# Second half of the attention output weights prefetched into "act" tiles among the last head's filler units

A Trainium2 kernel in Tile, reviewed for correctness before it was run.

## The reference

~~~python
import math
import jax, jax.numpy as jnp
from jax import lax
import numpy as np
D_MODEL = 1024
BATCH = 1
SEQ = 1024
DEPTH = 2
CHUNK = 64
N_MIXERS = 3
ALPHA = (2.0 * DEPTH) ** 0.25
BETA = (8.0 * DEPTH) ** -0.25
LN_EPS = 1e-5
RMS_EPS = 1e-6
SC_WIDTH = 3
MLA_HEADS = 8
QK_NOPE = 128
QK_ROPE = 64
V_HEAD = 128
Q_LORA = 3 * D_MODEL // 8
KV_LORA = D_MODEL // 4
ROPE_THETA = 10000.0
Q_BLOCK = 128
CONF_WIDTH = 31
D_FF = 4 * D_MODEL
N_A = len(range(0, DEPTH, N_MIXERS))
N_B = len(range(1, DEPTH, N_MIXERS))
N_C = len(range(2, DEPTH, N_MIXERS))
kernel_name = "hybrid_chunk_causal_deepnorm_trunk"
def _layer_norm(x, g, b):
    xf = x.astype(jnp.float32)
    mu = jnp.mean(xf, axis=-1, keepdims=True)
    var = jnp.mean(jnp.square(xf - mu), axis=-1, keepdims=True)
    y = (xf - mu) * lax.rsqrt(var + LN_EPS) * g.astype(jnp.float32) + b.astype(jnp.float32)
    return y.astype(x.dtype)
def _rms_norm(x, g):
    xf = x.astype(jnp.float32)
    y = xf * lax.rsqrt(jnp.mean(jnp.square(xf), axis=-1, keepdims=True) + RMS_EPS) * g.astype(jnp.float32)
    return y.astype(x.dtype)
def _causal_dwconv(x, w):
    k_width, c = w.shape
    return lax.conv_general_dilated(
        x, w[:, None, :].astype(x.dtype), window_strides=(1,), padding=[(k_width - 1, 0)],
        dimension_numbers=("NWC", "WIO", "NWC"), feature_group_count=c)
def _rope(x, cos, sin):
    x1, x2 = jnp.split(x, 2, axis=-1)
    c = cos[None, :, None, :].astype(x.dtype)
    s = sin[None, :, None, :].astype(x.dtype)
    return jnp.concatenate([x1 * c - x2 * s, x1 * s + x2 * c], axis=-1)
def _short_conv_mixer(x, w_in, conv_w, w_out):
    b_gate, c_gate, h = jnp.split(x @ w_in, 3, axis=-1)
    return (b_gate * _causal_dwconv(c_gate * h, conv_w)) @ w_out
def _mla_mixer(x, w_dq, g_q, w_uq, w_dkv, g_kv, w_uk, w_uv, w_o):
    bsz, seq, _ = x.shape
    pos = jnp.arange(seq, dtype=jnp.float32)
    inv_freq = ROPE_THETA ** (-jnp.arange(0, QK_ROPE, 2, dtype=jnp.float32) / QK_ROPE)
    ang = pos[:, None] * inv_freq[None, :]
    cos, sin = jnp.cos(ang), jnp.sin(ang)
    cq = _rms_norm(x @ w_dq, g_q)
    q = (cq @ w_uq).reshape(bsz, seq, MLA_HEADS, QK_NOPE + QK_ROPE)
    q_nope, q_pe = q[..., :QK_NOPE], _rope(q[..., QK_NOPE:], cos, sin)
    ckv_full = x @ w_dkv
    ckv = _rms_norm(ckv_full[..., :KV_LORA], g_kv)
    k_pe = _rope(ckv_full[..., None, KV_LORA:], cos, sin)[:, :, 0, :]
    k_nope = jnp.einsum("bsc,chd->bshd", ckv, w_uk)
    v = jnp.einsum("bsc,chd->bshd", ckv, w_uv)
    scale = (QK_NOPE + QK_ROPE) ** -0.5
    n_blk = seq // Q_BLOCK
    qn_b = q_nope.reshape(bsz, n_blk, Q_BLOCK, MLA_HEADS, QK_NOPE).transpose(1, 0, 2, 3, 4)
    qp_b = q_pe.reshape(bsz, n_blk, Q_BLOCK, MLA_HEADS, QK_ROPE).transpose(1, 0, 2, 3, 4)
    k_chunk = jnp.arange(seq) // CHUNK
    def block(args):
        qn, qp, blk = args
        s = (jnp.einsum("bqhd,bkhd->bhqk", qn, k_nope)
             + jnp.einsum("bqhd,bkd->bhqk", qp, k_pe)).astype(jnp.float32) * scale
        q_chunk = (blk * Q_BLOCK + jnp.arange(Q_BLOCK)) // CHUNK
        allowed = k_chunk[None, :] <= q_chunk[:, None]
        p = jax.nn.softmax(jnp.where(allowed[None, None], s, -jnp.inf), axis=-1).astype(v.dtype)
        return jnp.einsum("bhqk,bkhd->bqhd", p, v)
    o = lax.map(block, (qn_b, qp_b, jnp.arange(n_blk)))
    o = o.transpose(1, 0, 2, 3, 4).reshape(bsz, seq, MLA_HEADS * V_HEAD)
    return o @ w_o
def _conformer_conv_mixer(x, w_pw1, b_pw1, dw_w, dw_b, norm_g, norm_b, w_pw2, b_pw2):
    a, gate = jnp.split(x @ w_pw1 + b_pw1, 2, axis=-1)
    h = a * jax.nn.sigmoid(gate)
    h = _causal_dwconv(h, dw_w) + dw_b
    h = jax.nn.silu(_layer_norm(h, norm_g, norm_b))
    return h @ w_pw2 + b_pw2
def _sq_relu_mlp(x, w1, w2):
    return jnp.square(jax.nn.relu(x @ w1)) @ w2
def _normal(k, shape, fan_in, scale=1.0):
    return jax.random.normal(k, shape, jnp.float32) * (scale * fan_in ** -0.5)
def setup_inputs(seed: int = 0) -> dict:
    key = jax.random.key(seed)
    ks = iter(jax.random.split(key, 40))
    D = D_MODEL
    gain = lambda shape: 1.0 + 0.02 * jax.random.normal(next(ks), shape, jnp.float32)
    bias = lambda shape: 0.02 * jax.random.normal(next(ks), shape, jnp.float32)
    return {
        "x": jax.random.normal(next(ks), (BATCH, SEQ, D), jnp.float32),
        "sc_w_in": _normal(next(ks), (N_A, D, 3 * D), D),
        "sc_conv_w": _normal(next(ks), (N_A, SC_WIDTH, D), SC_WIDTH),
        "sc_w_out": _normal(next(ks), (N_A, D, D), D, BETA),
        "mla_w_dq": _normal(next(ks), (N_B, D, Q_LORA), D),
        "mla_g_q": gain((N_B, Q_LORA)),
        "mla_w_uq": _normal(next(ks), (N_B, Q_LORA, MLA_HEADS * (QK_NOPE + QK_ROPE)), Q_LORA),
        "mla_w_dkv": _normal(next(ks), (N_B, D, KV_LORA + QK_ROPE), D),
        "mla_g_kv": gain((N_B, KV_LORA)),
        "mla_w_uk": _normal(next(ks), (N_B, KV_LORA, MLA_HEADS, QK_NOPE), KV_LORA),
        "mla_w_uv": _normal(next(ks), (N_B, KV_LORA, MLA_HEADS, V_HEAD), KV_LORA, BETA),
        "mla_w_o": _normal(next(ks), (N_B, MLA_HEADS * V_HEAD, D), MLA_HEADS * V_HEAD, BETA),
        "cf_w_pw1": _normal(next(ks), (N_C, D, 2 * D), D),
        "cf_b_pw1": bias((N_C, 2 * D)),
        "cf_dw_w": _normal(next(ks), (N_C, CONF_WIDTH, D), CONF_WIDTH),
        "cf_dw_b": bias((N_C, D)),
        "cf_norm_g": gain((N_C, D)),
        "cf_norm_b": bias((N_C, D)),
        "cf_w_pw2": _normal(next(ks), (N_C, D, D), D, BETA),
        "cf_b_pw2": bias((N_C, D)),
        "ff_w1": _normal(next(ks), (DEPTH, D, D_FF), D, BETA),
        "ff_w2": _normal(next(ks), (DEPTH, D_FF, D), D_FF, BETA),
        "ln_mix_g": gain((DEPTH, D)),
        "ln_mix_b": bias((DEPTH, D)),
        "ln_ff_g": gain((DEPTH, D)),
        "ln_ff_b": bias((DEPTH, D)),
    }
def reference(x, sc_w_in, sc_conv_w, sc_w_out,
              mla_w_dq, mla_g_q, mla_w_uq, mla_w_dkv, mla_g_kv, mla_w_uk, mla_w_uv, mla_w_o,
              cf_w_pw1, cf_b_pw1, cf_dw_w, cf_dw_b, cf_norm_g, cf_norm_b, cf_w_pw2, cf_b_pw2,
              ff_w1, ff_w2, ln_mix_g, ln_mix_b, ln_ff_g, ln_ff_b):
    for i in range(DEPTH):
        m, j = i % N_MIXERS, i // N_MIXERS
        if m == 0:
            y = _short_conv_mixer(x, sc_w_in[j], sc_conv_w[j], sc_w_out[j])
        elif m == 1:
            y = _mla_mixer(x, mla_w_dq[j], mla_g_q[j], mla_w_uq[j], mla_w_dkv[j], mla_g_kv[j],
                           mla_w_uk[j], mla_w_uv[j], mla_w_o[j])
        else:
            y = _conformer_conv_mixer(x, cf_w_pw1[j], cf_b_pw1[j], cf_dw_w[j], cf_dw_b[j],
                                      cf_norm_g[j], cf_norm_b[j], cf_w_pw2[j], cf_b_pw2[j])
        x = _layer_norm(ALPHA * x + y, ln_mix_g[i], ln_mix_b[i])
        x = _layer_norm(ALPHA * x + _sq_relu_mlp(x, ff_w1[i], ff_w2[i]), ln_ff_g[i], ln_ff_b[i])
    return x
_drawn_inputs = setup_inputs
def setup_inputs(seed=0):
    import zlib
    import numpy as np
    out = dict(_drawn_inputs(seed))
    spreads = {}
    factors = {'mla_w_dq': 3.478,
     'mla_g_q': 8.0,
     'mla_w_uq': 3.49,
     'mla_w_dkv': 2.8,
     'mla_g_kv': 8.0,
     'mla_w_uk': 3.812}
    for name, (base, spread) in spreads.items():
        noise = np.random.default_rng([zlib.crc32(name.encode()), seed]).standard_normal(out[name].shape)
        drawn = base * np.exp(spread * noise) if base else spread * noise
        out[name] = __import__('jax').numpy.asarray(drawn.astype(out[name].dtype))
    for name, factor in factors.items():
        out[name] = (out[name] * factor).astype(out[name].dtype)
    return out
~~~

## The kernel before

This version passed the check below.

Parts that the change does not touch are left out, as marked.

~~~python
import concourse.bass as bass
import concourse.tile as tile
from concourse import mybir
from concourse.masks import make_identity
from concourse._compat import with_exitstack
F32 = mybir.dt.float32
F32R = mybir.dt.float32r
AF = mybir.ActivationFunctionType
ALU = mybir.AluOpType
AX = mybir.AxisListType
P = 128
T = 1024
D = 1024
NT = T // P
NK = D // P
HB = 512
HEADS = 8
DEPTH = 2
ALPHA = (2.0 * DEPTH) ** 0.25
LN_EPS = 1e-5
RMS_EPS = 1e-6
Q_LORA = 384
KV_LORA = 256
DFF = 4096
NF = DFF // P
SCALE = (128 + 64) ** -0.5
NEG = -3.0e38
GV_LN = 0
GV_CONV = 48
GV_GQ = 72
GV_GKV = 75
GV_N = 77
@with_exitstack
def trunk_kernel(ctx, tc, x, xT, w_sci, w_sco, w_lat, w_qk, w_rv, w_o, w_f1, w_f2, gvec, grow, rope, out):
    nc = tc.nc
    sb = ctx.enter_context(tc.tile_pool(name="sb", bufs=1))
    banks = []
    nb = [8]
    def psum(name):
        return tc.tile_pool(name=name, bufs=1, space=bass.MemoryType.PSUM, reuse_waits="tile")
    dr = ctx.enter_context(tc.tile_pool(name="dr", bufs=1, space=bass.MemoryType.DRAM))
    work = []
    def stage_pool(name):
        pool = tc.tile_pool(name=name, bufs=1, reuse_waits="tile")
        work.append(pool.__enter__())
        return pool
    NACT = 34
    def act1(dtype=F32R):
        return sb.tile([P, 2 * HB], dtype, tag="act", bufs=NACT, name="act")
    def act():
        t = act1()
        return t[:, 0:HB], t[:, HB:2 * HB]
    def tmp(w=T):
        return work[-1].tile([P, w], F32, tag="tmp", bufs=4, name="tmp")
    def row(w=HB):
        return work[-1].tile([P, w], F32, tag="row", bufs=4, name="row")
    def stat(w=8):
        return sb.tile([P, w], F32, tag="stat", bufs=10, name="stat")
    def xrt():
        return act1(F32)
    def psA():
        return banks[-1].tile([P, T], F32, tag="pA", bufs=2, name="pA")
    def psB():
        return banks[-1].tile([P, HB], F32, tag="pB", bufs=nb[0], name="pB")
    def split(src, hi, lo):
        nc.scalar.copy(hi, src)
        nc.vector.tensor_tensor(lo, src, hi.bitcast(F32), op=ALU.subtract)
    def wpair():
        t = work[-1].tile([P, 2 * T], F32R, tag="w", bufs=5, name="w")
        return t[:, 0:T], t[:, T:2 * T]
    def hbt():
        return work[-1].tile([P, HB], F32, tag="half", bufs=19, name="half")
    def fp1():
        return work[-1].tile([P, 2 * HB], F32R, tag="fp", bufs=8, name="fp")
# ... lines 75 to 77 left out
    def piece(src, w=T):
        wh, wl = wpair()
        for a in range(0, w, HB):
            b = min(w, a + HB)
            raw = work[-1].tile([P, HB], F32, tag="raw", bufs=2, name="raw")
            nc.sync.dma_start(raw[:, 0:b - a], src[:, a:b])
            split(raw[:, 0:b - a], wh[:, a:b], wl[:, a:b])
        return wh, wl
    def mm3(ps, lhs, rhs, first, last, go_on=False):
        (lh, ll), (rh, rl) = lhs, rhs
        nc.tensor.matmul(ps, lh, rh, start=first, stop=False, skip_group_check=go_on)
        nc.tensor.matmul(ps, lh, rl, start=False, stop=False, skip_group_check=go_on)
        nc.tensor.matmul(ps, ll, rh, start=False, stop=last, skip_group_check=go_on)
    def cols(pr, a, b):
        return pr[0][:, a:b], pr[1][:, a:b]
    ident = sb.tile([P, P], F32, name="ident")
    make_identity(nc, ident)
    ones = sb.tile([P, 1], F32, name="ones")
    nc.vector.memset(ones, 1.0)
    gv = sb.tile([P, GV_N], F32, name="gv")
    nc.gpsimd.dma_start(gv, gvec)
    eps = sb.tile([P, 1], F32, name="eps")
# ... lines 100 to 105 left out
    def token_out(t, lhs, wps, xr, first):
        n = len(lhs)
        c = slice((t % 4) * P, (t % 4 + 1) * P)
        for d in range(2):
# ... lines 110 to 123 left out
    def ln_half(xr, s, d):
        st = s[:, 0:12].rearrange("p (a b) -> p a b", a=2)
        nc.vector.bn_stats(st[:, d], xr[:, d * HB:(d + 1) * HB])
    def ln_stats(xr, s=None, d=0):
        cols = (0, 1) if s is None else (d,)
        s = stat(24) if s is None else s
        st = s[:, 0:12].rearrange("p (a b) -> p a b", a=2)
        for d in cols:
            nc.vector.bn_stats(st[:, d], xr[:, d * HB:(d + 1) * HB])
        mv = s[:, 12:14]
        nc.vector.bn_aggr(mv, st)
        var, r, t = mv[:, 1:2], s[:, 14:15], s[:, 15:16]
        nc.scalar.activation(t, var, AF.Sqrt, bias=eps)
# ... lines 137 to 144 left out
    def ln_T(l, half, k, xrs, y, cut):
# ... lines 146 to 152 left out
        h, lo = act()
        split(y, h, lo)
        return h, lo
    def ln_rows(l, new=row):
        gr = []
        for i in range(2):
            for d in range(2):
                r = new()
                nc.gpsimd.dma_start(r, grow[2 * l + i:2 * l + i + 1, d * HB:(d + 1) * HB].broadcast_to([P, HB]))
                gr.append(r)
        return gr
    def ln_affine(xr, gr, engs):
# ... lines 165 to 168 left out
    class Stage:
# ... lines 170 to 174 left out
        def pump(self, n):
            for _ in range(min(n, len(self.todo))):
                self.todo.pop(0)()
        def add_T(self, l, half, xrs, order=range(NK)):
            def mk(k):
                def f():
                    if self.keep:
                        if self.y[k] is None:
                            self.y[k] = act1(F32)
                        y = self.y[k][:, half * HB:(half + 1) * HB]
                    else:
                        y = act1(F32)[:, 0:HB]
                    self.xt[half][k] = ln_T(l, half, k, xrs, y, not (self.keep and half and k < 4))
                return f
            self.todo += [mk(k) for k in order]
    def last_chunk(l, lhs_of, wps, xrs, first, zs):
        st = Stage(True)
        for t in range(NT):
            token_out(t, lhs_of(t), wps, xrs[t], first)
            ln_z(xrs[t])
            nc.gpsimd.dma_start(zs[t * P:(t + 1) * P], xrs[t])
            if t == 3:
                st.add_T(l, 0, xrs)
            if t > 3:
                st.pump(4)
        st.add_T(l, 1, xrs, (4, 0, 5, 1, 6, 2, 7, 3))
        return st
    NPAIR = NF // 2
    LEAD = 4
# ... lines 204 to 209 left out
    def lead_sums(l, p, ws, after):
        r = [act1(F32), act1(F32)]
        s1 = act1(F32)[:, 0:HB]
        for i in range(2):
            nc.vector.tensor_copy(r[i][:, 0:1], after)
# ... lines 215 to 219 left out
    AHEAD = 6
    AHEAD2 = 4
    def ffn(l, lnl, st, zs, xa, hs, ws, out_l, finish, early=None):
        xc = {1: st.xt[0][0:4], 2: st.xt[0][4:8]}
        raw = {}
        s1w = {}
        held = {}
        def load(p):
            raw[p] = [act1(F32) for _ in range(1 if p < LEAD else 2)]
            for i, r in enumerate(raw[p]):
                nc.sync.dma_start(r, w_f1[l, p + NPAIR * i])
        def sums(p):
            s1w[p] = hbt()
            weight_sums(raw[p], s1w[p])
        def fetch(p, k):
            if k == 3:
                raw[p] = [act1(F32), None]
                nc.sync.dma_start(raw[p][0], ws[p][:, 0:T])
            else:
                raw[p][1] = act1(F32)
                nc.sync.dma_start(raw[p][1][:, 0:HB], ws[p][:, T:T + HB])
                nc.sync.dma_start(raw[p][1][:, HB:T], w_f1[l, p + NPAIR, :, HB:T])
                s1w[p] = hbt()
                nc.sync.dma_start(s1w[p], ws[p][:, T + HB:2 * T])
        def operand(p, k):
            src = s1w[p] if k == 5 else raw[p][k in (4, 7)]
            if k != 5:
                src = src[:, 0:HB] if k in (1, 6, 7) else src[:, HB:T]
            wh, wl = fpair()
            split(src, wh, wl)
            return wh, wl
        seq = [(p, k) for p in range(LEAD) for k in (1, 2)] + [(p, 3) for p in range(LEAD)]
        seq += [(p, k) for p in range(LEAD) for k in (6, 7, 5, 4)]
        seq += [(p, k) for p in range(LEAD, NPAIR) for k in (1, 2, 6, 7, 5, 3, 4)]
        ready = {}
        def ahead(n):
            while seq and len(ready) < n:
                p, k = seq.pop(0)
                if p not in raw:
                    load(p)
                if p < LEAD and k in (3, 6):
# ... lines 261 to 264 left out
            if not seq:
                ahead2(AHEAD - len(ready))
        chores = []
        def chore(k):
            while len(xc.get(k, ())) < 4:
                chores.pop(0)()
        def product(p, k):
# ... lines 272 to 286 left out
        def rest(p):
# ... lines 288 to 323 left out
            h4 = hbt()
            split(a22, h4.bitcast(F32R), a22.bitcast(F32R))
            for i, a in enumerate((h4, a22)):
                nc.sync.dma_start(hs[4, p][:, i], a)
            for k, a in ((1, a11), (5, s1), (6, s2), (7, s3), (2, a12), (3, s4)):
                (nc.sync if p < NPAIR - 1 else nc.gpsimd).dma_start(hs[k, p], a)
        def block(k, j):
            return {11: st.y[j][:, 0:HB], 12: st.y[j][:, HB:T],
                    21: st.y[j + 4][:, 0:HB], 22: st.y[j + 4][:, HB:T]}[k]
        def combine(j):
            add(block(12, j), block(22, j), block(12, j), ALU.subtract)
            add(block(11, j), block(12, j), block(11, j))
        def cut(k, b, j):
            h, lo = act()
            split(block(b, j), h, lo)
            xc.setdefault(k, []).append((h, lo))
        def diff(k, b, j):
            a = (22, 11) if k == 5 else (11, 21)
# ... lines 342 to 348 left out
        for p, n in enumerate((4, 4, 0, 0)):
            begin(p)
            st.pump(n)
            if p:
                for _ in range(2 if p < 3 else 4):
                    chores.pop(0)()
        st.pump(len(st.todo))
        xc[3] = st.xt[1][4:8]
        for p in range(LEAD):
            held[p][2] = hbt()
# ... lines 359 to 365 left out
        def part(d, p):
            if p // 2 not in d:
                d[p // 2] = act1(F32)
            return d[p // 2][:, (p % 2) * HB:(p % 2 + 1) * HB]
        def left(p, js):
            n = len(js) * P
            t = fp1()
            t = t.rearrange("p (a b) -> p a b", a=2)[:, :, 0:n]
            nc.sync.dma_start(t.bitcast(F32), hs[4, p][:, :, js[0] * P:js[0] * P + n])
            return t[:, 0], t[:, 1]
        def second(k, p):
# ... lines 377 to 379 left out
            if k != 4:
                hr = hbt()
                nc.sync.dma_start(hr, hs[k, p])
                hh, hl = act()
                split(hr, hh, hl)
            w = hbt() if k == 2 else part(tb if k in (3, 7) else ta, p)
            if k in (1, 2, 3):
                nc.sync.dma_start(w, block2(*{1: (0, 0), 2: (1, 0), 3: (1, 1)}[k]))
            wp = act() if k == 4 else fpair()
            split(w, *wp)
            if k in (2, 5, 6, 3):
                v = hbt()
                nc.sync.dma_start(v, block2(*{2: (0, 1), 5: (1, 1), 6: (1, 0), 3: (0, 1)}[k]))
                t = part(tb if k == 3 else ta, p)
                nc.vector.tensor_tensor(t, *((t, v) if k == 3 else (v, t)), op=ALU.subtract)
            return hh, hl, wp
        def ahead2(n):
            while seq2 and len(ready2) < n:
                ready2[seq2[0]] = second(*seq2[0])
                seq2.pop(0)
        xrs = []
        gr = []
        def affine(t):
            if not gr:
                gr.extend(ln_rows(lnl, hbt))
            xr = xrt()
            nc.sync.dma_start(xr, zs[t * P:(t + 1) * P])
            ln_affine(xr, gr, (nc.gpsimd, nc.gpsimd))
            nc.sync.dma_start(xa[t * P:(t + 1) * P], xr)
        def residual(t):
            xr = xrt()
            nc.sync.dma_start(xr, xa[t * P:(t + 1) * P])
            xrs.append(xr)
        for p in range(NPAIR):
            if p >= LEAD:
# ... lines 415 to 417 left out
            rest(p)
        st2 = Stage(False)
        quad = {1: (0, 0), 2: (0, 0), 5: (1, 1), 6: (0, 1), 3: (0, 1), 7: (1, 1), 4: (1, 0)}
        early_s = {}
# ... lines 422 to 432 left out
        X = Y = None
        for k in order2[:-1]:
            if k == 1:
                X = [psB() for _ in range(4)]
            elif k in (2, 5):
                Y = [psB() for _ in range(4)]
# ... lines 439 to 457 left out
            if k == 3:
                Y = pss = None
                post += [lambda j=j: finish(j, xrs, early_s[j], 1) for j in range(4)]
                if out_l is not None:
                    post.append(lambda: st2.add_T(out_l, 0, xrs))
        passes = ((0, 1), (2,), (3,))
        todo = [(js, p) for js in passes for p in range(NPAIR)]
        lefts, wps = {}, {}
        for js in passes:
            for p in range(NPAIR):
                if js == passes[0]:
                    ahead2(AHEAD2)
                    wps[p] = ready2.pop((4, p))[2]
                while todo and len(lefts) < (3 if len(wps) < 8 else 7):
                    lefts[todo[0]] = left(todo[0][1], todo[0][0])
                    todo.pop(0)
                hh, hl = lefts.pop((js, p))
                for i, j in enumerate(js):
                    c = slice(i * P, (i + 1) * P)
                    mm3(X[j], (hh[:, c], hl[:, c]), wps[p], False, p == NPAIR - 1, True)
                if p % 4 == 1:
                    st2.pump(1)
# ... lines 480 to 492 left out
    scope = psum("p0")
    banks.append(scope.__enter__())
    stage = stage_pool("s0")
    xa = dr.tile([T, D], F32, name="xa")
    zs = [dr.tile([T, D], F32, name="z%d" % i) for i in range(2)]
    hs = {(k, p): dr.tile([P, 2, HB], F32, name="h%d_%d" % (k, p)) if k == 4 else
          dr.tile([P, HB], F32, name="h%d_%d" % (k, p)) for k in range(1, 8) for p in range(NPAIR)}
    wss = [[dr.tile([P, 2 * T], F32, name="ws%d_%d" % (l, p)) for p in range(LEAD)] for l in range(DEPTH)]
    yd = {(c, h): dr.tile([P, HB], F32, name="yd%d_%d" % (c, h)) for c in range(NK) for h in range(2)}
    tiles = [m + c for c in range(4) for m in (8, 16, 0)]
    NU = len(tiles)
    xraw = [None] * NK
    xc = {(g, h): [] for g in range(2) for h in range(2)}
    raw, s1w, held, ready = {}, {}, {}, {}
    yt = {}
    def load_x(k, half):
        if xraw[k] is None:
            xraw[k] = act1(F32)
        nc.scalar.dma_start(xraw[k][:, half * HB:(half + 1) * HB], xT[k * P:(k + 1) * P, half * HB:(half + 1) * HB])
    def split_x(k, half):
        h, lo = act()
        split(xraw[k][:, half * HB:(half + 1) * HB], h, lo)
        xc[k // 4, half].append((h, lo))
    def load_w(u, i, a=0, b=T):
        r = raw.setdefault(u, [None, None])
        if r[i] is None:
            r[i] = act1(F32)
        nc.sync.dma_start(r[i][:, a:b], w_sci[tiles[u] + 4 * i][:, a:b])
    first = {(u, i): [fpair(), fpair()] for u, i in ((0, 0), (0, 1), (1, 0), (1, 1))}
    def first_k(k, ps):
# ... lines 523 to 525 left out
    def first_w(q):
        sl = slice((q % 2) * 256, (q % 2) * 256 + 256)
        for u, i in first:
            wh, wl = first[u, i][q // 2]
            split(raw[u][i][:, q * 256:q * 256 + 256], wh[:, sl], wl[:, sl])
    for q in range(4):
        load_x(2 * q, 0)
# ... lines 533 to 563 left out
    first.clear()
    raw.pop(0)
    raw.pop(1)
    xc[1], xc[2], xc[3] = xc[0, 0], xc[1, 0], xc[1, 1]
    xc.pop((0, 1))
    SLEAD = 3
# ... lines 570 to 573 left out
    def operand(u, k):
        if u not in raw:
            load_w(u, 0)
        if raw[u][1] is None and k not in (1, 2):
            load_w(u, 1)
        if k == (3 if u <= SLEAD else 6):
            s1w[u] = hbt()
            weight_sums(raw[u], s1w[u])
        src = s1w[u] if k == 5 else raw[u][k in (4, 7)]
        if k != 5:
            src = src[:, 0:HB] if k in (1, 6, 7) else src[:, HB:T]
        wh, wl = fpair()
        split(src, wh, wl)
        return wh, wl
    def ahead(n):
        while seq and len(ready) < n:
            ready[seq[0]] = operand(*seq[0])
            seq.pop(0)
# ... lines 592 to 596 left out
    def product(u, k):
        ahead(AHEAD)
        while len(xc.get(k, ())) < 4:
            chores.pop(0)()
        wp = ready.pop((u, k))
# ... lines 602 to 612 left out
    def cut(k, b, j):
        h, lo = act()
        split(xblock(b, j), h, lo)
        xc.setdefault(k, []).append((h, lo))
    def diff(k, b, j):
        a = (22, 11) if k == 5 else (11, 21)
# ... lines 619 to 649 left out
    def gates(u):
        c, i = divmod(u, 3)
        if i == 1:
            g, z = quad.pop(u - 1), quad.pop(u)
            us, quad[u] = [], []
            for q in range(4):
# ... lines 656 to 664 left out
                if q % 2:
                    stt(y[:, 0:2], us[-1][:, HB - 2:HB], 0)
                    stt(y[:, 0:1], us[-1][:, HB - 1:HB], 1)
                us.append(v)
                quad[u].append(y)
        elif i == 2:
            ys, b = quad.pop(u - 1), quad.pop(u)
            for q in range(4):
                ch, half = c + 4 * (q // 2), q % 2
                add(ys[q], ys[q], b[q], ALU.mult)
                if c < 3:
                    nc.sync.dma_start(yd[ch, half], ys[q])
                else:
                    yt[ch, half] = act()
                    split(ys[q], *yt[ch, half])
    gates(1)
    for u in range(2, SLEAD + 1):
# ... lines 682 to 689 left out
    def weight(i, new):
        wh, wl = new(), new()
        for a in (0, HB):
            r = hbt()
            nc.sync.dma_start(r, w_sco[i, :, a:a + HB])
            split(r, wh[:, a:a + HB], wl[:, a:a + HB])
        return wh, wl
    def get_y(c, half):
        r = hbt()
        nc.sync.dma_start(r, yd[c, half])
        yt[c, half] = act()
        split(r, *yt[c, half])
    one, two = (0, 4, 1, 5), (2, 6, 3, 7)
    wso = {}
    for c in one:
        extra.append(lambda c=c: wso.setdefault(c, weight(c, act1)))
        extra.append(lambda c=c: get_y(c, 0))
    for u in range(2, NU):
        if u > SLEAD:
# ... lines 709 to 716 left out
    for t in range(NT):
# ... lines 718 to 726 left out
        token_out(t, [yt[c, t // 4] for c in one], [wso[c] for c in one], xrs[t], True)
    st = last_chunk(0, lambda t: [yt[c, t // 4] for c in two], [wso[c] for c in two], xrs, False, zs[0])
    stage.__exit__(None, None, None)
    stage = stage_pool("s1")
    spill = dr.tile([T, D], F32, name="spill")
# ... lines 732 to 742 left out
    def early_lat():
        wh, wl = act1(), act1()
        for a in (0, HB):
            raw = work[-1].tile([P, HB], F32, tag="half", bufs=19, name="half")
            nc.scalar.dma_start(raw, w_lat[len(lw), :, a:a + HB])
            split(raw, wh[:, a:a + HB], wl[:, a:a + HB])
        lw.append((wh, wl))
    st, xrs = ffn(0, 0, st, zs[0], xa, hs, wss[0], 1, keep_z, early_lat)
    stage.__exit__(None, None, None)
    stage = stage_pool("s2")
    XT = st.xt
    lat = {}
    acc = {}
    def latent(i, half, wp):
# ... lines 757 to 761 left out
        if half == 0:
            lat[i] = act1(F32)
            if i in (0, 3):
                acc[i // 3] = act1(F32)
        lat[i, half] = lat[i][:, hs]
        nc.scalar.copy(lat[i, half], ps)
# ... lines 768 to 785 left out
        return r
    def rms_scale(rs, half, ids, gcol):
        r = psB()
        for j in range(4):
            nc.tensor.matmul(r[:, j * P:(j + 1) * P], rs[:, j:j + 1].broadcast_to([P, P]), ident,
                             start=True, stop=True)
        o = []
        for j, i in enumerate(ids):
            y = tmp(HB)
            nc.vector.scalar_tensor_tensor(y, lat[i, half], gv[:, gcol + j:gcol + j + 1], r,
                                           op0=ALU.mult, op1=ALU.mult)
            h, lo = act()
            split(y, h, lo)
            o.append((h, lo))
        return o
    for i in range(3):
        latent(i, 0, lw[i])
        st.pump(4)
    for i in range(3):
        latent(i, 1, lw[i])
        lead_sums(1, i, wss[1][i], lat[i, 1][:, 0:1])
    ropes = []
    for i in range(2):
        for half in range(2):
            r = row()
            nc.gpsimd.dma_start(r, rope[i, :, half * HB:(half + 1) * HB])
            ropes.append(r)
    def rotate(ps, half):
        ab = tmp()
        a, b = ab[:, 0:HB], ab[:, HB:T]
        for j in range(4):
            k = j ^ 1
            nc.scalar.copy(b[j * 32:(j + 1) * 32], ps[k * 32:(k + 1) * 32])
        nc.vector.tensor_tensor(a, ropes[half], ps, op=ALU.mult)
        nc.vector.tensor_tensor(b, b, ropes[2 + half], op=ALU.mult)
        nc.vector.tensor_tensor(a, a, b, op=ALU.add)
        return a
    lw = [piece(w_lat[i]) for i in range(3, 6)]
    kpe = []
    latent(3, 0, lw[0])
    lead_sums(1, 3, wss[1][3], lat[3, 0][:, 0:1])
    rs = [rms_rstd(0, half, Q_LORA) for half in range(2)]
    latent(3, 1, lw[0])
    cq = [rms_scale(rs[half], half, (0, 1, 2), GV_GQ) for half in range(2)]
    for half in range(2):
        latent(4, half, lw[1])
    for half in range(2):
        ps = latent(5, half, lw[2])
        if half == 0:
            rs = [rms_rstd(1, i, KV_LORA) for i in range(2)]
        h, lo = act()
        split(rotate(ps, half), h, lo)
        kpe.append((h, lo))
    ckv = [rms_scale(rs[half], half, (3, 4), GV_GKV) for half in range(2)]
    hw = {}
    qn, kn, qp, vv = {}, {}, {}, {}
    def evac(ps):
        h, lo = act()
        split(ps, h, lo)
        return h, lo
    def load_qk(h):
        hw["qk", h] = piece(w_qk[h], 640)
    def load_rv(j):
        hw["rv", j] = piece(w_rv[j], 896)
    def do_q(h, half):
        ps = psB()
        proj(ps, hw["qk", h], 0, 3, cq[half])
        qn[h, half] = evac(ps)
    def do_k(h, half):
        ps = psB()
        proj(ps, hw["qk", h], 384, 2, ckv[half])
        kn[h, half] = evac(ps)
    def do_rope(j, half):
        ps = psB()
        proj(ps, hw["rv", j], 0, 3, cq[half])
        a = rotate(ps, half)
        for e in range(2):
            s, o = slice(64 * e, 64 * e + 64), slice(64 - 64 * e, 128 - 64 * e)
            if half == 0:
                qp[2 * j + e] = act1()
            t = qp[2 * j + e][:, half * HB:(half + 1) * HB]
            nc.scalar.copy(t[s], a[s])
            nc.vector.tensor_tensor(t[o], a[s], t[s].bitcast(F32), op=ALU.subtract)
            qp[2 * j + e, half] = t
    def do_v(j, i):
        ps = psB()
        for n in range(2):
            kb = 2 * i + n
            for k in range(2):
                ch, cl = ckv[kb // 4][k]
                c = slice((kb % 4) * P, (kb % 4 + 1) * P)
                mm3(ps[:, n * 256:(n + 1) * 256], (ch[:, c], cl[:, c]),
                    cols(hw["rv", j], 384 + 256 * k, 640 + 256 * k), k == 0, k == 1)
        vv[j, i] = evac(ps)
    def proj_units(h):
        u = [lambda: load_qk(h)]
        if h % 2 == 0:
            u.append(lambda: load_rv(h // 2))
        u += [lambda half=half: do_q(h, half) for half in range(2)]
        if h % 2 == 0:
            u += [lambda half=half: do_rope(h // 2, half) for half in range(2)]
        u += [lambda half=half: do_k(h, half) for half in range(2)]
        if h % 2 == 0:
            u += [lambda i=i: do_v(h // 2, i) for i in range(4)]
        return u
    def score(h, qb):
        L = (qb + 1) * P
        ps = psB() if L <= HB else psA()
        c = slice((qb % 4) * P, (qb % 4 + 1) * P)
        qh, ql = (a[:, c] for a in qn[h, qb // 4])
        qr = qp[h, qb // 4][:, c]
        for half in range(2):
            n = min(max(L - half * HB, 0), HB)
            if n == 0:
                continue
            n = max(n, 256)
            o = ps[:, half * HB:half * HB + n]
            kh, kl = (a[:, 0:n] for a in kn[h, half])
            rh, rl = (a[:, 0:n] for a in kpe[half])
            nc.tensor.matmul(o, qh, kh, start=True, stop=False)
            nc.tensor.matmul(o, qh, kl, start=False, stop=False)
            nc.tensor.matmul(o, ql, kh, start=False, stop=False)
            nc.tensor.matmul(o, qr, rh, start=False, stop=False)
            nc.tensor.matmul(o, qr, rl, start=False, stop=True)
        nc.vector.memset(ps[0:64, L - 64:L], NEG)
        s = stat()
        nc.vector.reduce_max(s[:, 0:1], ps[:, 0:L], axis=AX.X)
        nc.vector.tensor_scalar(s[:, 1:2], s[:, 0:1], -SCALE, None, op0=ALU.mult)
        p = tmp()
        nc.scalar.activation(p[:, 0:L], ps[:, 0:L], AF.Exp, bias=s[:, 1:2], scale=SCALE, accum_out=s[:, 2:3])
        nc.vector.reciprocal(s[:, 3:4], s[:, 2:3])
        nc.vector.tensor_scalar(p[:, 0:L], p[:, 0:L], s[:, 3:4], None, op0=ALU.mult)
        return p
    pt = {}
    def transp(h, qb, p):
        g = qb // 2
        o = (qb % 2) * P
        if (h, g) not in pt:
            pt[h, g] = []
            for _ in range((2 * g + 1) // 4 + 1):
                a, b = wpair()
                pt[h, g].append((a.rearrange("p (k q) -> p k q", k=4), b.rearrange("p (k q) -> p k q", k=4)))
            kb = 2 * g + 1
            for a in pt[h, g][kb // 4]:
                nc.gpsimd.memset(a[:, kb % 4, 0:P].bitcast(F32), 0.0)
        for q4 in range(0, qb + 1, 4):
            n = min(4, qb + 1 - q4)
            ps = psB()
            for j in range(n):
                nc.tensor.transpose(ps[:, j * P:(j + 1) * P], p[:, (q4 + j) * P:(q4 + j + 1) * P], ident)
            a, b = pt[h, g][q4 // 4]
            src = ps[:, 0:n * P].rearrange("p (k q) -> p k q", k=n)
            split(src, a[:, 0:n, o:o + P], b[:, 0:n, o:o + P])
    oT = {}
    def pv(h, g):
        if h not in oT:
            oT[h] = xrt()
        ps = psB()
        n = 2 * g + 2
        e = (h % 2) * P
        for kb in range(n):
            vh, vl = vv[h // 2, kb // 2]
            c = slice((kb % 2) * 256 + e, (kb % 2) * 256 + e + P)
            a, b = pt[h, g][kb // 4]
            mm3(ps[:, 0:256], (vh[:, c], vl[:, c]), (a[:, kb % 4], b[:, kb % 4]), kb == 0, kb == n - 1)
        nc.scalar.copy(oT[h][:, g * 256:(g + 1) * 256], ps[:, 0:256])
    for f in proj_units(0):
        f()
    nxt = proj_units(1)
    for _ in range(3):
        nxt.pop(0)()
    scope.__exit__(None, None, None)
    scope = psum("p1")
    banks.append(scope.__enter__())
    nb[0] = 4
    units = [(h, qb) for h in range(HEADS) for qb in range(NT)]
    ot = {}
    wo = []
    xrs = []
    def split_o(h, half):
        ot[h, half] = evac(oT[h][:, half * HB:(half + 1) * HB])
    def attended(t):
        xrs.append(xrt())
        nc.gpsimd.dma_start(xrs[t], spill[t * P:(t + 1) * P])
        token_out(t, [ot[i, t // 4] for i in range(4)], wo, xrs[t], True)
    def out_units():
        u = []
        for h in range(4):
            u.append(lambda: wo.append(piece(w_o[len(wo)])))
            u.append(lambda h=h: split_o(h, 0))
        u += [lambda t=t: attended(t) for t in range(2)]
        u += [lambda h=h: split_o(h, 1) for h in range(4)]
        u += [lambda t=t: attended(t) for t in range(2, 6)]
        u += [lambda half=half: split_o(4, half) for half in range(2)]
        u.append(lambda: attended(6))
        u += [lambda half=half: split_o(5, half) for half in range(2)]
        u.append(lambda: attended(7))
        return u
    ps_ = {}
    fill = []
    pend = []
    LAG = 2
    def turn(j):
        h, qb = units[j]
        transp(h, qb, ps_.pop(j))
        if qb % 2 == 1:
            pend.append((h, qb // 2))
    for i, (h, qb) in enumerate(units):
        if qb == 0:
            while fill:
                fill.pop(0)()
            fill = nxt if h == 0 else proj_units(h + 1) if h + 1 < HEADS else out_units()
        ps_[i] = score(h, qb)
        for _ in range(3):
            if fill:
                fill.pop(0)()
        while pend:
            pv(*pend.pop(0))
        if i >= LAG:
            turn(i - LAG)
    for j in range(len(units) - LAG, len(units)):
        turn(j)
        while pend:
            pv(*pend.pop(0))
    while fill:
        fill.pop(0)()
    scope.__exit__(None, None, None)
    scope = psum("p2")
    banks.append(scope.__enter__())
    nb[0] = 8
    for half in range(2):
        for h in range(6, 8):
            split_o(h, half)
    wo = [piece(w_o[4 + i]) for i in range(4)]
    st = last_chunk(2, lambda t: [ot[4 + i, t // 4] for i in range(4)], wo, xrs, False, zs[1])
    stage.__exit__(None, None, None)
    stage = stage_pool("s3")
    ogr = []
    def emit(t, xrs, s, d):
        if not ogr:
            ogr.extend(ln_rows(3, hbt))
        gr = ogr
        xr = xrs[t]
        mu, r, s = ln_stats(xr, s, d)
        nc.vector.tensor_scalar(s[:, 17:18], mu, r, -1.0, op0=ALU.mult, op1=ALU.mult)
        for d in range(2):
            c = slice(d * HB, (d + 1) * HB)
            if t == NT - 1:
                nc.vector.scalar_tensor_tensor(xr[:, c], xr[:, c], mu, gr[d], op0=ALU.subtract, op1=ALU.mult)
                nc.vector.scalar_tensor_tensor(xr[:, c], xr[:, c], r, gr[2 + d], op0=ALU.mult, op1=ALU.add)
            else:
                nc.scalar.activation(xr[:, c], xr[:, c], AF.Identity, scale=r, bias=s[:, 17:18])
                nc.vector.tensor_tensor(xr[:, c], xr[:, c], gr[d], op=ALU.mult)
                nc.vector.tensor_tensor(xr[:, c], xr[:, c], gr[2 + d], op=ALU.add)
            (nc.sync if t == NT - 1 and d else nc.scalar if t == NT - 1 else nc.gpsimd).dma_start(
                out[t * P:(t + 1) * P, c], xr[:, c])
    ffn(1, 2, st, zs[1], xa, hs, wss[1], None, emit)
    stage.__exit__(None, None, None)
    scope.__exit__(None, None, None)
def layout(inputs):
    import numpy as np
    c = np.ascontiguousarray
    g = {k: np.asarray(v) for k, v in inputs.items()}
    f = np.float32
    def ktile(w):
        kk, m = w.shape
        return c(w.reshape(kk // P, P, m).transpose(1, 0, 2).reshape(P, kk // P * m))
    def mtile(w):
        kk, m = w.shape
        return c(w.reshape(kk // P, P, m // P, P).transpose(2, 1, 0, 3).reshape(m // P, P, kk))
    x = g["x"][0]
    dkv = g["mla_w_dkv"][0]
    kpe = dkv[:, KV_LORA:]
    lat = np.concatenate([g["mla_w_dq"][0], dkv[:, :KV_LORA], kpe, kpe], 1)
    uq = g["mla_w_uq"][0].reshape(Q_LORA, HEADS, 192)
    uk, uv = g["mla_w_uk"][0], g["mla_w_uv"][0]
    w_qk = np.stack([np.concatenate([ktile(uq[:, h, :P]), ktile(uk[:, h])], 1) for h in range(HEADS)])
    w_rv = np.stack([np.concatenate([ktile(uq[:, 2 * j:2 * j + 2, P:].reshape(Q_LORA, P)),
                                     ktile(uv[:, 2 * j:2 * j + 2].reshape(KV_LORA, 2 * P))], 1)
                     for j in range(HEADS // 2)])
    lns = [g["ln_mix_g"][0], g["ln_mix_b"][0], g["ln_ff_g"][0], g["ln_ff_b"][0],
           g["ln_mix_g"][1], g["ln_mix_b"][1], g["ln_ff_g"][1], g["ln_ff_b"][1]]
    col = lambda v: v.reshape(-1, P).T
    gvec = np.concatenate([col(v) for v in lns[:6]] + [col(g["sc_conv_w"][0][i]) for i in range(3)]
                          + [col(g["mla_g_q"][0]), col(g["mla_g_kv"][0])], 1)
    inv = (10000.0 ** (-np.arange(0, 64, 2, dtype=np.float64) / 64)).astype(f)
    ang = (np.arange(T, dtype=f)[:, None] * inv[None, :]).astype(np.float64)
    cos, sin = np.cos(ang).astype(f).T, np.sin(ang).astype(f).T
    rope = np.stack([np.concatenate([cos] * 4), np.concatenate([-sin, sin, -sin, sin])])
    return {
        "in_x": c(x), "in_xT": c(x.T), "in_w_sci": mtile(g["sc_w_in"][0]),
        "in_w_sco": c(g["sc_w_out"][0].reshape(NK, P, D)), "in_w_lat": mtile(lat),
        "in_w_qk": c(w_qk), "in_w_rv": c(w_rv), "in_w_o": c(g["mla_w_o"][0].reshape(NK, P, D)),
        "in_w_f1": np.stack([mtile(w) for w in g["ff_w1"]]), "in_w_f2": c(g["ff_w2"].reshape(DEPTH, NF, P, D)),
        "in_gvec": c(gvec), "in_grow": np.stack(lns), "in_rope": c(rope),
    }
def kernel(**inputs):
    import numpy as np
    import concourse.bacc as bacc
    from concourse.bass_utils import run_bass_kernel_spmd
    nc = bacc.Bacc("TRN2", target_bir_lowering=False, num_devices=1)
    arrays = layout(inputs)
    args = [nc.dram_tensor(n, a.shape, mybir.dt.from_np(a.dtype), kind="ExternalInput").ap()
            for n, a in arrays.items()]
    args.append(nc.dram_tensor("out_0", (T, D), F32, kind="ExternalOutput").ap())
    with tile.TileContext(nc) as tc:
        trunk_kernel(tc, *args)
    r = run_bass_kernel_spmd(nc, [arrays], core_ids=[0])
    return r.results[0]["out_0"].reshape(1, T, D)
~~~

## The change

The last four tiles of `w_o` were loaded and split only after the attention loop, so the second output-projection pass had to wait for their DMAs. The change adds `next_wo`, which loads one tile in two halves through the `raw` staging tag and splits it into two `act` tiles. Four such units are placed among the filler units of head 7, next to the `split_o` and `attended` units. `last_chunk` then reads the ready list `wo2` in place of four fresh `piece` calls.

~~~diff
--- before.py
+++ after.py
@@ -967,20 +967,28 @@
     def attended(t):
         xrs.append(xrt())
         nc.gpsimd.dma_start(xrs[t], spill[t * P:(t + 1) * P])
         token_out(t, [ot[i, t // 4] for i in range(4)], wo, xrs[t], True)
+    wo2 = []
+    def next_wo():
+        wh, wl = act1(), act1()
+        for a in (0, HB):
+            raw = work[-1].tile([P, HB], F32, tag="raw", bufs=2, name="raw")
+            nc.sync.dma_start(raw, w_o[4 + len(wo2), :, a:a + HB])
+            split(raw, wh[:, a:a + HB], wl[:, a:a + HB])
+        wo2.append((wh, wl))
     def out_units():
         u = []
         for h in range(4):
             u.append(lambda: wo.append(piece(w_o[len(wo)])))
             u.append(lambda h=h: split_o(h, 0))
         u += [lambda t=t: attended(t) for t in range(2)]
         u += [lambda h=h: split_o(h, 1) for h in range(4)]
         u += [lambda t=t: attended(t) for t in range(2, 6)]
-        u += [lambda half=half: split_o(4, half) for half in range(2)]
-        u.append(lambda: attended(6))
-        u += [lambda half=half: split_o(5, half) for half in range(2)]
-        u.append(lambda: attended(7))
+        u += [next_wo] + [lambda half=half: split_o(4, half) for half in range(2)]
+        u += [next_wo, lambda: attended(6)]
+        u += [next_wo] + [lambda half=half: split_o(5, half) for half in range(2)]
+        u += [next_wo, lambda: attended(7)]
         return u
     ps_ = {}
     fill = []
     pend = []
@@ -1015,10 +1023,9 @@
     nb[0] = 8
     for half in range(2):
         for h in range(6, 8):
             split_o(h, half)
-    wo = [piece(w_o[4 + i]) for i in range(4)]
-    st = last_chunk(2, lambda t: [ot[4 + i, t // 4] for i in range(4)], wo, xrs, False, zs[1])
+    st = last_chunk(2, lambda t: [ot[4 + i, t // 4] for i in range(4)], wo2, xrs, False, zs[1])
     stage.__exit__(None, None, None)
     stage = stage_pool("s3")
     ogr = []
     def emit(t, xrs, s, d):
~~~

## The check

The check is the build for the chip, then a run in the instruction-level simulator with its race detector on. The run must end, and the outputs must be finite and agree with the reference within bounds. The ways it can end:

A. it passes
B. a data race: two accesses to the same memory (SBUF, PSUM or DRAM) that nothing orders, a PSUM bank conflict among them
C. a semaphore race: a wait that different increments can meet, or an increment or clear that is not ordered with a wait and can change what the wait sees
D. deadlock or hang: instructions wait on each other for ever, whether the build finds the cycle, the simulator stops, or the run times out
E. NaN or inf turns up in an output or on the way
F. wrong values: finite, but they differ from the reference by more than the check allows
G. a read of memory that was never written or still holds another tile's data, or an access out of bounds
H. the build refuses the kernel: no space, an operand or instruction that the hardware rules do not allow, or a check of the builder such as low-precision accumulation
I. the chip stops the program with an error

## The review, before the run

**Indices, layout, numerics.** `w_o[4 + len(wo2), :, a:a + HB]` reads tiles 4 to 7, because the append follows both halves. Each pair is a high and a low [P, 1024] tile, the shape `piece` gave. Both halves are written before any matmul. The values are unchanged, and Tile orders the DMA, the split and the matmuls.

**`raw` tag.** It has two slots, and each is freed by its own split. This is safe.

**`act` tag, 34 slots, during head 7.** After unit 24 the live tiles are:
- `kpe` 2, `qn` 2, `kn` 2, `qp` 1 and `vv` 4, which is at most 11;
- `oT[5..7]`, 3;
- `ot[0..3,1]`, 4, and `ot[4,*]`, 2;
- `xrs[0..6]`, 7;
- three `wo2` pairs, 6.

That is at most 33, which fits.

**`act` tag in `last_chunk`.** At t = 5 program order would want about 36 tiles: `xrs` 8, `ot` 4, `wo2` 8, `y` plus `xt` 16. The token passes for t = 6 and 7 need no new `act` tile, so they can run early and free `wo2`. This is tight but not circular.

**Unit count.** The loop runs three fillers per score, so head 7 has 8 × 3 = 24 places. The old list had exactly 24 units, and `attended(7)` was the last, run at i = 63 before `turn(61)`. The new list has 28. Unit 24 is the third `next_wo`. The two `split_o(5, ...)`, the fourth `next_wo` and `attended(7)` fall to the trailing `while fill`, after `turn(61)`, `turn(62)`, `pv(7,2)`, `turn(63)` and `pv(7,3)`.

**`w` tag: the place that deserves the least trust.** `wpair` has `bufs=5`. The first four `wo` pieces still come from `piece`, so they hold four of the five slots. Their last reader is `attended(7)`, through `token_out(..., wo, ...)`. One slot remains for `pt`.

- `pt[7,0]` and `pt[7,1]` need one pair each and take turns in that slot.
- `pt[7,2]` needs two pairs, from `(2 * g + 1) // 4 + 1` with g = 2. The memset for kb = 5 writes pair 1 first, so pair 1 takes the fifth slot once `pv(7,1)` is done.
- Pair 0 is first written by the split in `turn(60)`. It must wait for a `wo` tile to be released, hence for `attended(7)`.

In the old order this resolved. `attended(7)` needed only `pB` banks behind the two transpose tiles of `turn(60)`. One of those was stuck, and three of the four `pB` slots still moved.

**`pB` tag, `nb[0] = 4`, new order.** `token_out` must use `psB`, since it also runs where `nb[0]` is 8 and all eight banks belong to `pB`. The `pB` tiles ahead of `attended(7)` now include:
- the q4 = 0 transposes of `turn(60)` and `turn(61)`, both waiting to split into pair 0;
- both transposes of `turn(62)`, whose `pt[7,3]` pairs queue behind pair 0 in the `w` tag.

That is four held tiles in four slots. Next in order is the `ps` of `pv(7,2)`, whose first matmul (kb = 0) reads pair 0. First writes of one tag go in code order, so the `psB` tiles of `attended(7)` cannot be written before it.

The cycle is: pair 0 waits for a `wo` release; the release waits for `attended(7)`; `attended(7)` waits for a `pB` slot behind `pv(7,2)`; `pv(7,2)` waits for pair 0. Reordering of ready work cannot break it, and no other tile in the `w` tag is due for release. The builder should find this slot deadlock.

**Races and PSUM conflicts.** No manual semaphores are added. The tile pools keep the bank rules as before.

Chances: A 6%, B 1%, C 1%, D 87%, E 0%, F 1%, G 1%, H 3%, I 0%.

Forecast: D

## The result

The version deadlocked.

~~~text
DeadlockException: Deadlock detected!
Tile w_12520 (needed by I-12529, InstTensorCopy from kernel.py::66) is waiting for a slot of tag 'w' (without tag= or offset=, a tile's tag is its name) of pool 's2' (bufs=5); all of that tag's slots are held by w_12037, w_12049, w_12112, w_12152, w_12521.
If the tiles on a line above must be live at the same time, raise bufs= for their tag or give some of them another tag.
  line 1098, in kernel: with tile.TileContext(nc) as tc:
~~~

## The repair

A later version passed the same check. Against the failing version:

~~~diff
--- before.py
+++ after.py
@@ -962,38 +962,39 @@
     ot = {}
     wo = []
     xrs = []
     def split_o(h, half):
         ot[h, half] = evac(oT[h][:, half * HB:(half + 1) * HB])
     def attended(t):
         xrs.append(xrt())
         nc.gpsimd.dma_start(xrs[t], spill[t * P:(t + 1) * P])
         token_out(t, [ot[i, t // 4] for i in range(4)], wo, xrs[t], True)
-    wo2 = []
-    def next_wo():
+    def weight_o(i, spread):
+        if not spread:
+            return piece(w_o[i])
         wh, wl = act1(), act1()
         for a in (0, HB):
             raw = work[-1].tile([P, HB], F32, tag="raw", bufs=2, name="raw")
-            nc.sync.dma_start(raw, w_o[4 + len(wo2), :, a:a + HB])
+            nc.sync.dma_start(raw, w_o[i, :, a:a + HB])
             split(raw, wh[:, a:a + HB], wl[:, a:a + HB])
-        wo2.append((wh, wl))
+        return wh, wl
     def out_units():
         u = []
         for h in range(4):
-            u.append(lambda: wo.append(piece(w_o[len(wo)])))
+            u.append(lambda h=h: wo.append(weight_o(h, h > 1)))
             u.append(lambda h=h: split_o(h, 0))
         u += [lambda t=t: attended(t) for t in range(2)]
         u += [lambda h=h: split_o(h, 1) for h in range(4)]
         u += [lambda t=t: attended(t) for t in range(2, 6)]
-        u += [next_wo] + [lambda half=half: split_o(4, half) for half in range(2)]
-        u += [next_wo, lambda: attended(6)]
-        u += [next_wo] + [lambda half=half: split_o(5, half) for half in range(2)]
-        u += [next_wo, lambda: attended(7)]
+        u += [lambda half=half: split_o(4, half) for half in range(2)]
+        u += [lambda: attended(6)]
+        u += [lambda half=half: split_o(5, half) for half in range(2)]
+        u += [lambda: attended(7)]
         return u
     ps_ = {}
     fill = []
     pend = []
     LAG = 2
     def turn(j):
         h, qb = units[j]
         transp(h, qb, ps_.pop(j))
         if qb % 2 == 1:
@@ -1015,22 +1016,24 @@
         turn(j)
         while pend:
             pv(*pend.pop(0))
     while fill:
         fill.pop(0)()
     scope.__exit__(None, None, None)
     scope = psum("p2")
     banks.append(scope.__enter__())
     nb[0] = 8
+    wo = [weight_o(4 + i, False) for i in range(2)]
     for half in range(2):
         for h in range(6, 8):
             split_o(h, half)
-    st = last_chunk(2, lambda t: [ot[4 + i, t // 4] for i in range(4)], wo2, xrs, False, zs[1])
+    wo += [weight_o(6 + i, False) for i in range(2)]
+    st = last_chunk(2, lambda t: [ot[4 + i, t // 4] for i in range(4)], wo, xrs, False, zs[1])
     stage.__exit__(None, None, None)
     stage = stage_pool("s3")
     ogr = []
     def emit(t, xrs, s, d):
         if not ogr:
             ogr.extend(ln_rows(3, hbt))
         gr = ogr
         xr = xrs[t]
         mu, r, s = ln_stats(xr, s, d)
~~~

## Which parts matter

Each of these was run through the same check:

- only the part of the repair at lines 976 to 978 (from `nc.sync.dma_start(raw, w_o[4 + len(wo2), :, a:a + HB])`) of the failing version: was refused by the build ("IndexError: index 62 for dimension 0 is out of range [0, 8) for [8, 128, 1024]. Note bass does not support negative indexing. /   line 1099, in kernel: trunk_kernel(tc, *args) /   line 1009, in trunk_kernel: fill.pop(0)()")
- only the part of the repair at lines 987 to 990 (from `u += [next_wo] + [lambda half=half: split_o(4, half) for half in range`) of the failing version: was refused by the build ("IndexError: list index out of range /   line 1099, in kernel: trunk_kernel(tc, *args) /   line 1027, in trunk_kernel: st = last_chunk(2, lambda t: [ot[4 + i, t // 4] for i in range(4)], wo2, xrs, False, zs[1])")
- the repair without its part at lines 982 to 982 (from `u.append(lambda: wo.append(piece(w_o[len(wo)])))`) of the failing version: passed the check
- the repair without its part at lines 1024 to 1024 (from `for half in range(2):`) of the failing version: gave wrong values ("output 0 (1, 1024, 1024): relative error 8.170e-01 (under 2e-2 is asked for); farthest at (0, 565, 146): -2.4364728927612305 for 1.7331876754760742")

## Why

**What the message names.** Line 66 is `nc.scalar.copy(hi, src)` inside `split`. The waiting tile `w_12520` and the holder `w_12521` have adjacent numbers. In the code shown, only the loop in `transp` calls `wpair` twice in a row, and it does so for g = 2 or 3.

Counting on from there: two tiles (12520, 12521), two memsets, one `pB` tile and four transposes lead to 12529, the copy into pair 0. This assumes one counter numbers tiles and instructions, which fits. The memset goes to `kb // 4` = 1, so pair 1 takes its slot first. The other four holders are older, as the four `wo` pieces are. With those held, the first two-pair group of head 7 is `pt[7, 2]`, made in `turn(60)`.

**Code order, waiter first.** Three units run per score, so head 7 has 24 places, and the old list had 24 units. `turn(60)`, the waiter, runs at i = 62. In the old order `attended(7)`, the last reader of the four `wo` tiles, came next at i = 63, before `turn(61)`. The new list has 28 units, so the last four run in the trailing `while fill`. The order is now `turn(60)`, `turn(61)`, `turn(62)`, `pv(7, 2)`, `turn(63)`, `pv(7, 3)`, `attended(7)`.

**Who waits for whom.** Tag `w` has five slots: four hold `wo` and one holds pair 1 of `pt[7, 2]`. Pair 0 waits for one of them.
- The four `wo` tiles wait for `attended(7)`.
- Pair 1 waits for `pv(7, 2)`, which also reads pair 0.
- `attended(7)` needs `pB` slots (`nb[0] = 4`), and a tag is first written in code order. The q4 = 0 transposes of `turn(60)` and `turn(61)` cannot be split into pair 0. Both transposes of `turn(62)` wait for `pt[7, 3]`, queued behind pair 0. All four slots are held, with `pv(7, 2)` next in line.

In the old order only one `pB` tile was stuck ahead of `attended(7)`, so the `wo` tiles were released.

**The repair.** It takes the `next_wo` units out, so the list has 24 units and `attended(7)` returns to i = 63. Tiles 4 to 7 are again loaded with `piece` after the loop. This removes the cycle rather than silencing the check, but it gives up the prefetch inside the loop.

The runs of parts sort the rest.
- Without the line 982 part the repair passed. Moving `wo[2]` and `wo[3]` to `act` is therefore not needed; it only loosens `w`.
- Without the line 1024 part the values were wrong. `wo` then still begins with tiles 0 to 3, so `last_chunk` gets the wrong weights. That part binds the right weights and has nothing to do with the deadlock.
- The parts at 976 to 978 and 987 to 990, each alone, ended in an IndexError. They are incomplete edits and say nothing about the slots.

**Not settled.** No run separates the place of `attended(7)` from the `act` tiles that `next_wo` took. By count `act` was not the block: with the scores done about 31 of 34 are needed up to `attended(7)`. The body of `token_out` is left out. Its use of `psB` is inferred from phase p2, where all eight banks go to `pB`. The message names only the `w` side. Whether keeping `next_wo` with only the line 982 change, or with `attended(7)` placed earlier, would build is not run. Whether `last_chunk` with `wo2` in `act` would have fitted is also open, since the build stopped first.

## On a chip

Nothing reaches a chip: the exception is raised at line 1098, `with tile.TileContext(nc) as tc:`, while slots are being assigned, so no program is produced. This rests on the tool message; nothing shown says what a chip would do.

## The review in hindsight

The review was right in the letter. The message confirms the `w` side of its mechanism, and the `pB` side follows from the code. The deciding step was counting the filler places: "head 7 has 8 × 3 = 24 places", against 28 units in the new list. That put `attended(7)` behind `turn(62)` and `pv(7,2)`.

It then asked which tile gets the last `w` slot. It saw from the memset that "pair 1 takes the fifth slot", leaving pair 0 to wait. The message shows this pattern: the lower of two adjacent tiles waits and the higher holds.

Following the wait into the `pB` tag closed the cycle. The four `w` holders alone do not separate the two versions, because the old order also had four `wo` tiles held when pair 0 was wanted. The review said why that one resolved.

Its remark that `last_chunk` is "tight but not circular" for `act` was neither confirmed nor refuted, because the build stopped before that could matter. It did not affect the forecast.

## What to carry to other kernels

When units are added to a list that is drained a fixed number at a time, count the places and see which units fall past the end of the loop. The last reader of a long-held tile may be among them. Then list, in code order, the first writes of each small tag that stand between a waiting tile and that last reader, because a tile whose first write cannot run blocks every later one of its tag, and a tile that cannot be released keeps its slot. A cycle can run through two tags while the message names only one.
